# A change to a kernel

A Trainium2 kernel in raw Bass for eight cores. Each change is traced through the code before it is run; then its result is given, and at the end why.

## The inputs

From the reference program:

~~~python
D_MODEL = 2048
BATCH = 4
SEQ = 2048
DEPTH = 1
DEC_BATCH = 128
DEC_SEQ = 8
PAST_LEN = 16384
CHUNK = 128
A_GROUPS = 4
A_GROUP_DIM = 256
A_WIDTH = A_GROUPS * A_GROUP_DIM
R_HEADS = 8
R_QK_DIM = 128
R_V_DIM = 256
R_QK_WIDTH = R_HEADS * R_QK_DIM
R_V_WIDTH = R_HEADS * R_V_DIM
R_CHUNK = 128
N_MEM = 256
M_HEADS = 4
M_HEAD_DIM = 256
M_WIDTH = M_HEADS * M_HEAD_DIM
N_BRANCH = 3
D_FF = -(-8 * D_MODEL // (3 * 256)) * 256
ALPHA = (2.0 * DEPTH) ** 0.25
BETA = (8.0 * DEPTH) ** -0.25
ROPE_BASE = 10000.0
LN_EPS = 1e-5
OFF_AU = N_BRANCH * D_MODEL
OFF_AV = OFF_AU + A_WIDTH
OFF_RQ = OFF_AV + A_WIDTH
OFF_RK = OFF_RQ + R_QK_WIDTH
OFF_RV = OFF_RK + R_QK_WIDTH
OFF_RG = OFF_RV + R_V_WIDTH
OFF_MQ = OFF_RG + R_V_WIDTH
IN_WIDTH = OFF_MQ + M_WIDTH
def setup_inputs(seed: int = 0) -> dict:
    key = jax.random.key(seed)
    ks = jax.random.split(key, 32)
    f32 = jnp.float32
    def nrm(k, shape, scale):
        return jax.random.normal(k, shape, f32) * scale
    L = DEPTH
    return {
        'x_prompt': nrm(ks[0], (BATCH, SEQ, D_MODEL), 1.0),
        'x_sample': nrm(ks[1], (DEC_BATCH, DEC_SEQ, D_MODEL), 1.0),
        'mem_prompt': nrm(ks[2], (BATCH, N_MEM, D_MODEL), 1.0),
        'state_ret': nrm(ks[3], (L, DEC_BATCH, R_HEADS, R_QK_DIM, R_V_DIM), 0.1),
        'cache_mem_k': nrm(ks[4], (L, DEC_BATCH, N_MEM, M_HEADS, M_HEAD_DIM), 1.0),
        'cache_mem_v': nrm(ks[5], (L, DEC_BATCH, N_MEM, M_HEADS, M_HEAD_DIM), 1.0),
        'w_in': nrm(ks[6], (L, D_MODEL, IN_WIDTH), D_MODEL ** -0.5),
        'sgu_ln_g': 1.0 + nrm(ks[7], (L, A_GROUPS, A_GROUP_DIM), 0.02),
        'sgu_ln_b': nrm(ks[8], (L, A_GROUPS, A_GROUP_DIM), 0.02),
        'sgu_w': nrm(ks[9], (L, A_GROUPS, CHUNK, CHUNK), CHUNK ** -0.5),
        'sgu_b': 1.0 + nrm(ks[10], (L, A_GROUPS, CHUNK), 0.02),
        'w_proj_a': nrm(ks[11], (L, A_WIDTH, D_MODEL), BETA * A_WIDTH ** -0.5),
        'ret_gn_g': 1.0 + nrm(ks[12], (L, R_V_WIDTH), 0.02),
        'w_proj_b': nrm(ks[13], (L, R_V_WIDTH, D_MODEL), BETA * R_V_WIDTH ** -0.5),
        'w_mem_k': nrm(ks[14], (L, D_MODEL, M_WIDTH), D_MODEL ** -0.5),
        'w_mem_v': nrm(ks[15], (L, D_MODEL, M_WIDTH), D_MODEL ** -0.5),
        'w_proj_c': nrm(ks[16], (L, M_WIDTH, D_MODEL), BETA * M_WIDTH ** -0.5),
        'w_out': nrm(ks[17], (L, D_MODEL, D_MODEL), BETA * D_MODEL ** -0.5),
        'ln1_g': 1.0 + nrm(ks[18], (L, D_MODEL), 0.02),
        'ln1_b': nrm(ks[19], (L, D_MODEL), 0.02),
        'w_ffn_gate': nrm(ks[20], (L, D_MODEL, D_FF), D_MODEL ** -0.5),
        'w_ffn_up': nrm(ks[21], (L, D_MODEL, D_FF), D_MODEL ** -0.5),
        'w_ffn_down': nrm(ks[22], (L, D_FF, D_MODEL), BETA * D_FF ** -0.5),
        'ln2_g': 1.0 + nrm(ks[23], (L, D_MODEL), 0.02),
        'ln2_b': nrm(ks[24], (L, D_MODEL), 0.02),
    }
~~~

## The kernel

This version passes the check below. Parts that the changes do not touch are left out, as marked.

~~~python
import contextlib
import math
import numpy as np
import concourse.bass as bass
import concourse.mybir as mybir
from concourse.bass_utils import run_bass_kernel_spmd
F32 = mybir.dt.float32
BF16 = mybir.dt.bfloat16
AF = mybir.ActivationFunctionType
ALU = mybir.AluOpType
AX = mybir.AxisListType
D = 2048
NPRE = 8
NOWN = 8
NT = NOWN + 1
# ... lines 16 to 26 left out
EPS = 1e-5
ARENA_WORDS = 53200
TG = [(0, 512), (512, 512), (1024, 128)]
class Signal:
# ... lines 31 to 38 left out
    def now(self):
        return self.sem, self.n
class Banks:
    def __init__(self, tiles, ids, where, held):
        self.tiles, self.ids, self.where, self.held, self.i = tiles, ids, where, held, 0
    def take(self, t, what, key, freed):
        b = self.ids[self.i % len(self.ids)]
        self.i += 1
        if b in self.held:
            signal, at = self.held[b]
            t.wait_ge(*signal[at])
        self.held[b] = freed
        self.where[(what,) + key] = b
        return self.tiles[b]
def build_program(counts, where):
    nc = bass.Bass("TRN2", target_bir_lowering=False)
    def din(name, shape):
        return nc.dram_tensor(name, list(shape), F32, kind="ExternalInput").ap()
    def dout(name, shape):
        return nc.dram_tensor(name, list(shape), F32, kind="ExternalOutput").ap()
# ... lines 59 to 63 left out
    state = din("state", [8, 128, 16, 256])
# ... lines 65 to 67 left out
    w_av = din("w_av", [128, 16, 1024])
# ... lines 69 to 74 left out
    w_fd = din("w_fd", [11, 4, 128, 4, 512])
    sgu_wT = din("sgu_wT", [128, 2, 4, 128])
    sgu_bb = din("sgu_bb", [1, 2 * 4 * 128])
# ... lines 78 to 84 stand in the diff
    st_p = dout("st_p", [8, 128, 256])
    mk_o = dout("mk_o", [256, 1024])
    mv_o = dout("mv_o", [256, 1024])
    st_s = dout("st_s", [8, 128, 16, 256])
# ... lines 89 to 93 left out
    with contextlib.ExitStack() as es:
# ... lines 95 to 97 left out
        def sig(name, by=1):
            return Signal(es.enter_context(nc.semaphore(name)), counts.setdefault(name, {}), by)
        def landing(name, n=1):
            return [sig("%s_in%d" % (name, i), 16) for i in range(n)]
        def banks(ids):
            return Banks(ps, ids, where, held)
        def bank(what, *key):
            return ps[where.get((what,) + key, 0)]
        def f32(a, n):
# ... lines 107 to 114 stand in the diff
        X0, B0_, T0, R0 = 1264, 10480, 19696, 21744
        xT = bf(X0, 9216).rearrange("p (i k n) -> p i k n", i=NT, k=16)
        bT = bf(B0_, 9216).rearrange("p (k n) -> p k n", k=16)
        Tall = f32(T0, 2048).rearrange("p (h e) -> p h e", h=8)
# ... lines 119 to 122 left out
        kf0 = [f32(q0 + i * 128, 128) for i in range(2)]
        t10, t20 = f32(q0 + 256, 128), f32(q0 + 384, 128)
# ... lines 125 to 168 stand in the diff
        vp = bf(34544, 1024).rearrange("p (t n) -> p t n", t=2)
        memT = bf(37616, 2048).rearrange("p (k m) -> p k m", k=16)
# ... lines 171 to 198 left out
        cs_in, cb_in, cfp_in, cfo_in = (sig(n, 16) for n in ("cs_in", "cb_in", "cfp_in", "cfo_in"))
        xp_in, xo_in = landing("xp", NPRE), landing("xo", NT)
        wkv_in = landing("wkv", 2)
# ... lines 202 to 213 stand in the diff
            sig(n) for n in ("va_mm", "z_mm", "u_mm", "va_act", "u_act", "a_dve"))
        mem_in, wkp_in, mst_out, wq_in = sig("mem_in", 16), landing("wkp", 2), landing("mst", 2), landing("wq", 3)
        c_pe, c_act, c_dve = sig("c_pe"), sig("c_act"), sig("c_dve")
# ... lines 217 to 219 left out
        m_pe, m_act, m_dve = sig("m_pe"), sig("m_act"), sig("m_dve")
        ln_in, wo_in, xres_in = sig("ln_in", 16), landing("wo", 4), landing("xres", 3)
        o_pe, o_act, o_dve, o_pool, y_out = sig("o_pe"), sig("o_act"), sig("o_dve"), sig("o_pool"), sig("y_out", 16)
# ... lines 223 to 242 stand in the diff
            held.clear()
            ring = banks(range(8))
# ... lines 245 to 249 left out
            ring_a, ring_d = banks(range(4)), banks(range(4, 8))
            pre_items = [(h, i) for h in range(8) for i in range(NPRE)]
            for step in range(len(pre_items) + 1):
# ... lines 253 to 263 left out
                if step:
# ... lines 265 to 267 left out
                    p = ring_d.take(t, "d0", (h, i), (t0_up, (h, i)))
# ... lines 269 to 309 stand in the diff
                if it:
                    (h, i), j = it, nth(*it)
                    t.wait_ge(*b_dve["sm", h, i])
                    t.wait_ge(*v_ev[it])
                    p = ring_o.take(t, "o", it, (b_dve, ("on",) + it))
                    t.matmul(p[:, 0:256], scm[j % 3], v_b[j % 5], start=True, stop=False)
# ... lines 316 to 343 stand in the diff
                    i = step
                    for n in range(2):
                        p = ring.take(t, "va", (i, n), (va_act, ("g", i, n)))
# ... lines 347 to 350 left out
                if step:
# ... lines 352 to 355 left out
                    for hf in range(2):
# ... lines 357 to 361 left out
                        x.then_inc(*z_mm(i, hf))
# ... lines 363 to 495 left out
        def act_program(a):
            def copy(dst, src):
                return a.activation(dst, src, AF.Copy)
            a.wait_ge(*cs_in[0])
            for j in range(64):
# ... lines 501 to 504 left out
                a.activation(kf0[j % 2], bank("kv0", h, i)[:, 0:128], AF.Copy, scale=kscale[:, h:h + 1]).then_inc(*kf0_ev(h, i))
                if j >= 3:
                    a.wait_ge(*d0_mm[(j - 3) // 8, (j - 3) % 8])
                copy(vb0[j % 3], bank("kv0", h, i)[:, 128:384]).then_inc(*vb0_ev(h, i))
            a.wait_ge(*t0_up[7, 7])
            def cast_state(h, i):
                c = h * 8 + i
# ... lines 512 to 576 stand in the diff
                    if i >= 2:
                        a.wait_ge(*va_act["vb", i - 2])
                    a.activation(vg[i % 2][:, n * 512:(n + 1) * 512], bank("va", i, n), AF.Gelu_apprx_tanh).then_inc(*va_act("g", i, n))
                a.wait_ge(*a_dve["var", i])
                a.activation(atm, atm, AF.Sqrt).then_inc(*va_act("sq", i))
# ... lines 582 to 584 left out
                copy(vlb[i % 3], vg[i % 2]).then_inc(*va_act("vb", i))
            for c in range(8):
                for gi, (o, n) in enumerate(TG):
# ... lines 588 to 591 left out
                    a.activation(ug[j % 2][:, 0:n], bank("u", c, gi)[:, 0:n], AF.Gelu_apprx_tanh).then_inc(*u_act(c, gi))
            a.wait_ge(*a_dve["a", 7, 2])
            for j in range(4):
                for mt in range(2):
# ... lines 596 to 598 left out
                    copy(mst[j % 2][:, mt, :], bank("mkv", j, mt)).then_inc(*c_act("ms", j, mt))
# ... lines 600 to 671 left out
        def dve_program(v):
            step_ = vstep
            def rotary(dst, src, nqk, cos, sin, t1, t2, signal, *key):
                cs_ = cos.to_broadcast([128, nqk, 128])
                sa = sin[:, :, 0:64].to_broadcast([128, nqk, 64])
                sb = sin[:, :, 64:128].to_broadcast([128, nqk, 64])
                v.tensor_tensor(t1, src, cs_, ALU.mult)
                v.tensor_tensor(t2[:, :, 0:64], src[:, :, 64:128], sa, ALU.mult)
                v.tensor_tensor(t2[:, :, 64:128], src[:, :, 0:64], sb, ALU.mult).then_inc(*step_())
                v.wait_ge(*step_.now())
                v.tensor_tensor(dst, t1, t2, ALU.add).then_inc(*signal(*key))
            v.memset(Tall, 0.0).then_inc(*step_())
            v.wait_ge(*step_.now())
            v.wait_ge(*cfp_in["s"])
            one = lambda x: x.rearrange("p (j d) -> p j d", j=1)
            for step in range(65):
# ... lines 688 to 696 left out
                if step:
# ... lines 698 to 701 left out
                    v.scalar_tensor_tensor(Tall[:, h, :], Tall[:, h, :], decay(h, 128), bank("d0", h, i)[:, 0:256],
                                           ALU.mult, ALU.add).then_inc(*t0_up(h, i))
# ... lines 704 to 733 stand in the diff
                    v.wait_ge(*sc_mm[it])
                    if j >= 3:
# ... lines 736 to 798 stand in the diff
                                ).then_inc(*a_dve(*(("wsb",) if w else ("wsb0",))))
            for step in range(NT + 1):
                if step < NT:
# ... lines 802 to 808 left out
                    y.then_inc(*step_())
                    v.wait_ge(*step_.now())
                    for q in range(4):
                        y = v.bn_aggr(amv[:, q, :], ast[:, q, :])
                    y.then_inc(*step_())
                    v.wait_ge(*step_.now())
                    v.tensor_scalar(atm, amv[:, :, 1], EPS, None, ALU.add).then_inc(*a_dve("var", i))
                    v.wait_ge(*va_act["sq", i])
                    v.reciprocal(ars, atm).then_inc(*step_())
                    v.wait_ge(*step_.now())
# ... lines 819 to 906 left out
            v.tensor_copy(cT[:, 4:8, 1024:1152], bank("cs", 1).rearrange("p (k n) -> p k n", k=4)).then_inc(*c_dve("cs", 1))
# ... lines 908 to 936 left out
                v.tensor_scalar(ls[:, 26:27], ls[:, 25:26], EPS, None, ALU.add).then_inc(*o_dve("var", *at))
# ... lines 938 to 960 left out
            for g in range(NG):
                if g >= 2:
                    v.wait_ge(*f_pe["d", g - 2, 3, 8])
                for cl in range(GC):
                    c = g * GC + cl
                    for gi, (o, n) in enumerate(TG):
                        v.wait_ge(*f_act["s", c, gi])
                        v.wait_ge(*f_pe["u", c, gi])
                        v.tensor_tensor(hT[g % 2][:, cl, o:o + n], sgt[(c * 3 + gi) % 3][:, 0:n], bank("fu", c, gi)[:, 0:n],
                                        ALU.mult).then_inc(*f_dve("h", c, gi))
                order = [(n, i) for n in range(4) for i in range(NT)]
                for n, i in (order if g < NG - 1 else sorted(order, key=lambda z: z[1])):
# ... lines 973 to 975 left out
                    v.tensor_tensor(y, y, bank("d", g, n, i), ALU.add).then_inc(*f_dve("d", g, n, i))
# ... lines 977 to 979 left out
        def pool_program(g):
            def x_pre_tile(i):
                g.dma_start(out=xP[:, i, :, :], in_=xT_pre[i]).then_inc(*xp_in[i](0))
            def x_own_tile(i):
                g.dma_start(out=xT[:, i, :, :], in_=xT_own[i]).then_inc(*xo_in[i](0))
            def head_kv(h):
                g.dma_start(out=wkv[h % 2], in_=w_ret[h, :, :, 128:512]).then_inc(*wkv_in[h % 2](h))
            def head_all(h):
                g.dma_start(out=wh[h % 2], in_=w_ret[h]).then_inc(*wh_in[h % 2](h))
# ... lines 989 to 991 left out
                x_pre_tile(i)
# ... lines 993 to 1011 stand in the diff
                g.dma_start(out=wu[c % 3], in_=w_au[c]).then_inc(*wu_in[c % 3](c))
# ... lines 1013 to 1044 left out
            def add_bias(at):
                j = at[1]
                g.wait_ge(*o_dve[("g",) + at])
                g.tensor_tensor(R[j], R[j], LNT[:, 2048:4096], ALU.add).then_inc(*o_pool("b", *at))
# ... lines 1049 to 1063 left out
                add_bias(("f", i))
        def sp_program(s):
# ... lines 1066 to 1094 stand in the diff
                s.wait_ge(*c_act["ms", j, 1])
                s.dma_start(out=(mv_o if j >= 2 else mk_o)[:, (j % 2) * 512:(j % 2 + 1) * 512].rearrange("(t p) n -> p t n", p=128),
                            in_=mst[j % 2]).then_inc(*mst_out[j % 2](j))
            s.wait_ge(*m_pe["c", 15, 2])
            s.dma_start(out=LNT, in_=vec_ln[0:1, 0:4096].partition_broadcast(128)).then_inc(*ln_in("o"))
# ... lines 1100 to 1105 left out
            s.dma_start(out=LNT, in_=vec_ln[0:1, 4096:8192].partition_broadcast(128)).then_inc(*ln_in("f"))
            for i in range(NT):
                s.wait_ge(*o_pool["b", "f", i])
# ... lines 1109 to 1115 stand in the diff
        @block.tensor
        def _(t):
            pe_program(t)
        @block.scalar
        def _(a):
            act_program(a)
        @block.vector
        def _(v):
            dve_program(v)
        @block.gpsimd
        def _(g):
            pool_program(g)
        @block.sync
        def _(s):
            sp_program(s)
    return nc
def _core_consts(half):
# ... lines 1133 to 1136 left out
    cos2 = np.zeros((128, 17, 128), f32)
    sin2 = np.zeros((128, 17, 128), f32)
    for ti in range(17):
# ... lines 1140 to 1149 left out
        cos2[:, ti, 64:] = c
        sin2[:, ti, :64] = -s
# ... lines 1152 to 1167 stand in the diff
    maskT_p = (i >= j).astype(f32)
    maskT_s = ((i >= j) & (i // 8 == j // 8)).astype(f32)
    bm = (np.arange(128)[None, :] // 8 == np.arange(16)[:, None]).astype(f32)
    blockmask = np.broadcast_to(bm.reshape(1, 16 * 128), (128, 16 * 128))
# ... lines 1172 to 1174 left out
def kernel(x_prompt, x_sample, mem_prompt, state_ret, cache_mem_k, cache_mem_v,
# ... lines 1176 to 1244 left out
    st_s = np.zeros((1, 128, 8, 128, 256), f32)
# ... lines 1246 to 1259 left out
~~~

## The check

Each version is built for the chip and then run in the instruction-level simulator with its race detector on. The run must end, and the outputs must be finite and agree with the reference within bounds. A version can fail by a data race, a semaphore race, a deadlock, NaN or inf, wrong values, a read of memory that it has not written, or a refusal by the build. The simulator fills memory that was never written with NaN and refuses most reads of bytes that still belong to an earlier tile. The race detector takes semaphore waits and drains, with what follows from them, as order. Queue order serves between TensorE's matmuls and transposes, except in the row-tile case below; on another engine it does not order a compute instruction's write after an earlier compute instruction's read, whatever the distance. It also counts as data races, when nothing orders them, two engines on one PSUM bank and 32-partition quadrant, reads included; two matmuls from different row tiles of one tiling mode into one bank and quadrant; and two Pool instructions in which different Q7 cores both read or both write the same 16 partitions, the cores being counted from each operand's start partition. A wait on an engine's compute instruction covers its earlier compute instructions. Most reads of SBUF or PSUM bytes last written under another tensor's name are refused, padding included.

## Change 1, to the kernel above

~~~diff
--- before.py
+++ after.py
@@ -78,7 +78,7 @@
     vec_a = din("vec_a", [1, 2 * 1024])
     vec_g = din("vec_g", [1, 2048])
     vec_ln = din("vec_ln", [1, 4 * 2048])
-    cst_f = din("cst_f", [128, 17 * 128 * 2 + 16 + 16 + 16])
+    cst_f = din("cst_f", [128, 17 * 128 * 2 + 16 + 32 + 16])
     cst_b = din("cst_b", [128, 128 * 3 + 16 * 128])
     y_own = dout("y_own", [NOWN * 128, D])
     y_smp = dout("y_smp", [128, D])
@@ -107,8 +107,8 @@
             return arena[:, a:a + n]
         def bf(a, n):
             return arena[:, a:a + n].bitcast(BF16)
-        cs = f32(0, 48)
-        qscale, kscale, rowmask = cs[:, 0:16], cs[:, 16:32], cs[:, 32:48]
+        cs = f32(53136, 64)
+        epsq, kscale, rowmask = cs[:, 0:16], cs[:, 16:40], cs[:, 48:64]
         cb = bf(48, 1216)
         ident, maskT_p, maskT_s = cb[:, 0:128], cb[:, 128:256], cb[:, 256:384]
         blockmask = cb[:, 384:384 + 2048].rearrange("p (b i) -> p b i", b=16)
@@ -125,44 +125,43 @@
         kb0 = [bf(q0 + 512 + i * 64, 64) for i in range(3)]
         vb0 = [bf(q0 + 704 + i * 128, 128) for i in range(3)]
         CFO = f32(R0, 2304).rearrange("p (w t d) -> p w t d", w=2, t=9)
-        s0 = f32(R0 + 2304, 4096).rearrange("p (b e) -> p b e", b=16)
         wh = [bf(R0 + 17408 + i * 6144, 6144).rearrange("p (k n) -> p k n", k=16) for i in range(2)]
         gng = [f32(R0 + 29696 + i * 256, 256) for i in range(2)]
-        at = [R0 + 6400]
+        s0 = [f32(a, 2048).rearrange("p (b e) -> p b e", b=8) for a in (R0 + 2304, R0 + 4352, R0 + 6400)]
+        at = [R0 + 8448]
         def place(n):
             at[0] += n
             return at[0] - n
-        qk_f = [f32(place(256), 256).rearrange("p (j d) -> p j d", j=2) for _ in range(2)]
         t1_f = f32(place(256), 256).rearrange("p (j d) -> p j d", j=2)
         t2_f = f32(place(256), 256).rearrange("p (j d) -> p j d", j=2)
         qk_b = [bf(place(128), 128).rearrange("p (j d) -> p j d", j=2) for _ in range(5)]
         qkT = [bf(place(128), 128).rearrange("p (j d) -> p j d", j=2) for _ in range(4)]
         v_b = [bf(place(128), 128) for _ in range(5)]
+        v_s = bf(place(128), 128)
         scm = [bf(place(64), 64) for _ in range(3)]
         S_bf = [bf(place(128), 128) for _ in range(2)]
-        sg_f = [f32(place(256), 256) for _ in range(NT)]
-        gst = [f32(place(12), 12) for _ in range(2)]
-        on_f = f32(place(256), 256)
+        sg_f = [f32(place(256), 256) for _ in range(5)]
+        gst = [f32(place(12), 12) for _ in range(3)]
+        on_f = [f32(R0 + 30208 + i * 256, 256) for i in range(2)]
         bg_b = [bf(place(128), 128) for _ in range(3)]
         qmk = bf(place(1024), 1024).rearrange("p (b i) -> p b i", b=16)
         kmk = bf(place(1024), 1024).rearrange("p (b d) -> p b d", b=16)
         s0bf = bf(place(2048), 2048).rearrange("p (b e) -> p b e", b=16)
-        stmp = f32(place(512), 512).rearrange("p (b e) -> p b e", b=2)
         assert at[0] <= R0 + 17408, at[0] - R0
         aT = bf(19696, 4608).rearrange("p (k n) -> p k n", k=8)
-        WV = bf(24304, 8192).rearrange("p (k n) -> p k n", k=16)
-        LNA = f32(32496, 2048)
-        BSB = f32(34544, 1024).rearrange("p (w g i) -> p w g i", w=2, g=4)
-        WSF = f32(35568, 1024).rearrange("p (w g i) -> p w g i", w=2, g=4)
-        WSB = bf(36592, 512).rearrange("p (w g i) -> p w g i", w=2, g=4)
-        zT = f32(37104, 9216).rearrange("p (k n) -> p k n", k=8)
-        vg = [f32(46320 + i * 1024, 1024) for i in range(2)]
-        vlb = [bf(48368 + i * 512, 512) for i in range(3)]
-        ast = f32(49904, 24).rearrange("p (g s) -> p g s", g=4)
-        amv = f32(49928, 8).rearrange("p (g s) -> p g s", g=4)
-        atm, ars = f32(49936, 4), f32(49940, 4)
-        wu = [bf(50032 + i * 1024, 1024).rearrange("p (k n) -> p k n", k=16) for i in range(3)]
-        ug = [f32(24304 + i * 512, 512) for i in range(2)]
+        WV = bf(R0 + 17408, 8192).rearrange("p (k n) -> p k n", k=16)
+        LNA = f32(33520, 2048)
+        BSB = f32(35568, 1024).rearrange("p (w g i) -> p w g i", w=2, g=4)
+        WSF = f32(36592, 1024).rearrange("p (w g i) -> p w g i", w=2, g=4)
+        WSB = bf(37616, 512).rearrange("p (w g i) -> p w g i", w=2, g=4)
+        zT = f32(24304, 9216).rearrange("p (k n) -> p k n", k=8)
+        vg = [f32(47344 + i * 1024, 1024) for i in range(2)]
+        vlb = [bf(49392 + i * 512, 512) for i in range(3)]
+        ast = f32(50928, 24).rearrange("p (g s) -> p g s", g=4)
+        amv = f32(50952, 8).rearrange("p (g s) -> p g s", g=4)
+        atm, ars = f32(50960, 4), f32(50964, 4)
+        wu = [bf(a, 1024).rearrange("p (k n) -> p k n", k=16) for a in (38128, 51008, 52032)]
+        ug = [f32(R0 + 17408 + i * 512, 512) for i in range(2)]
         cT = bf(24304, 4608).rearrange("p (k n) -> p k n", k=8)
         qmT = bf(28912, 4608).rearrange("p (k n) -> p k n", k=8)
         kTp = bf(33520, 1024).rearrange("p (k m) -> p k m", k=8)
@@ -202,12 +201,12 @@
         kv0_mm, kf0_ev, vb0_ev, rot0, d0_mm, t0_up = (
             sig(n) for n in ("kv0_mm", "kf0_ev", "vb0_ev", "rot0", "d0_mm", "t0_up"))
         wh_in, gng_in = landing("wh", 2), landing("gng", 2)
-        s0_in, s0_out, tall_out = sig("s0_in", 16), sig("s0_out", 16), sig("tall_out", 16)
-        g_mm, qkv_mm, qk_tr, sc_mm, o_mm, dT_mm, bg_tr, ds_mm = (
-            sig(n) for n in ("g_mm", "qkv_mm", "qk_tr", "sc_mm", "o_mm", "dT_mm", "bg_tr", "ds_mm"))
-        g_silu, qk_ev, v_ev, qkT_act, S_cast, rstd_act, bT_act, s0_cast, s0_new = (
-            sig(n) for n in ("g_silu", "qk_ev", "v_ev", "qkT_act", "S_cast", "rstd_act", "bT_act", "s0_cast", "s0_new"))
-        b_dve = sig("b_dve")
+        s0_in, s0_out, tall_out = landing("s0", 3), [sig("s0_out%d" % i, 16) for i in range(3)], sig("tall_out", 16)
+        vg_mm, qk_mm, qk_tr, sc_mm, o_mm, dT_mm, bg_tr, ds_mm = (
+            sig(n) for n in ("vg_mm", "qk_mm", "qk_tr", "sc_mm", "o_mm", "dT_mm", "bg_tr", "ds_mm"))
+        g_silu, v_ev, qkT_act, S_cast, bT_act, s0_cast = (
+            sig(n) for n in ("g_silu", "v_ev", "qkT_act", "S_cast", "bT_act", "s0_cast"))
+        b_dve, b_pool = sig("b_dve"), sig("b_pool")
         wv_in, atab_in, wu_in = sig("wv_in", 16), sig("atab_in", 16), landing("wu", 3)
         cvs_out = sig("cvs_out", 16)
         va_mm, z_mm, u_mm, va_act, u_act, a_dve = (
@@ -223,20 +222,24 @@
         wgu_in, wd_in = landing("wgu", 6), landing("wd", 4)
         f_pe, f_act, f_dve = sig("f_pe"), sig("f_act"), sig("f_dve")
         block = es.enter_context(nc.Block())
-        b_items = [(h, i) for h in range(8) for i in range(NT)]
-        def head_at(step):
-            return step // NT if step % NT == 3 and step // NT < 8 else None
+        b_items = [(h, i) for h in range(8) for i in [NOWN] + list(range(NOWN))]
         def item(step, lag):
             return b_items[step - lag] if 0 <= step - lag < len(b_items) else None
         def nth(h, i):
-            return h * NT + i
+            return h * NT + (i + 1) % NT
         def decay(h, n):
             return math.exp(n * math.log1p(-(2.0 ** (-5.0 - h))))
         def by_act(h, i):
-            return nth(h, i) % 2 == 0
+            return True
+        def ds_item(step):
+            h, bp = step // NT, step % NT - 1
+            return (h, bp) if h < 8 and bp >= 0 else None
+        def s0_of(h, bp):
+            return s0[(2 * h + bp // 4) % 3][:, (bp % 4) * 2:(bp % 4) * 2 + 2, :]
+        B_STEPS = len(b_items) + 5
         m_groups = (("g0", (4, 5)), ("a", (0,)), ("g1", (6, 7)), ("b", (1, 2)), ("g2", (8, 9)), ("c", (3,)))
         def pe_use(h, i):
-            return ds_mm[h, 7] if i == NOWN else dT_mm[h, i]
+            return o_mm[h, i] if i == NOWN else dT_mm[h, i]
         def o_of_cast(c):
             return o_mm[c // 8, c % 8]
         def pe_program(t):
@@ -269,41 +272,24 @@
                     j = h * NPRE + i
                     t.matmul(p[:, 0:256], kb0[j % 3], vb0[j % 3], start=True, stop=True).then_inc(*d0_mm(h, i))
             t.wait_ge(*cb_in[0])
-            ring_a, ring_t, ring_o, ring_dt, ring_ds = (
-                banks((0, 1)), banks((2, 3, 4)), banks((5, 6)), banks((7,)), banks((7, 5, 6)))
-            for step in range(len(b_items) + 4):
-                h = head_at(step)
-                if h is not None:
-                    for i in range(NT):
-                        if h == 0:
-                            t.wait_ge(*xo_in[i][0])
-                        p = ring_a.take(t, "g", (h, i), (g_silu, (h, i)))
-                        for k in range(16):
-                            x = t.matmul(p[:, 0:256], xT[:, i, k, :], wh[h % 2][:, k, 512:768],
-                                         start=k == 0, stop=k == 15)
-                        x.then_inc(*g_mm(h, i))
+            ring_qk, ring_vg, ring_t, ring_o, ring_ds = (
+                banks((0, 1)), banks((2,)), banks((3, 4)), banks((5, 6)), banks((7,)))
+            for step in range(B_STEPS):
                 it = item(step, 0)
                 if it:
                     h, i = it
                     if h == 0:
                         t.wait_ge(*xo_in[i][0])
-                    if i == 0:
+                    if i == NOWN:
                         t.wait_ge(*wh_in[h % 2][h])
-                    p = ring_a.take(t, "qkv", it, (v_ev, it))
+                    p = ring_qk.take(t, "qk", it, (b_dve, ("rot",) + it))
                     for k in range(16):
-                        x = t.matmul(p, xT[:, i, k, :], wh[h % 2][:, k, 0:512], start=k == 0, stop=k == 15)
-                    x.then_inc(*qkv_mm(h, i))
-                it = item(step, 1)
+                        x = t.matmul(p[:, 0:256], xT[:, i, k, :], wh[h % 2][:, k, 0:256], start=k == 0, stop=k == 15)
+                    x.then_inc(*qk_mm(h, i))
+                it = item(step, 2)
                 if it:
                     j = nth(*it)
-                    t.wait_ge(*b_dve[("rot",) + it])
-                    p = ring_t.take(t, "qkT", it, (qkT_act, it) if by_act(*it) else (b_dve, ("qkT",) + it)).bitcast(BF16)
-                    t.transpose(p[:, 0:128], qk_b[j % 5][:, 0, :], ident)
-                    t.transpose(p[:, 128:256], qk_b[j % 5][:, 1, :], ident).then_inc(*qk_tr(*it))
-                it = item(step, 2)
-                if it:
-                    j = nth(*it)
-                    t.wait_ge(*(qkT_act[it] if by_act(*it) else b_dve[("qkT",) + it]))
+                    t.wait_ge(*qkT_act[it])
                     p = ring_t.take(t, "sc", it, (b_dve, ("sm",) + it))
                     t.matmul(p[:, 0:128], qkT[j % 4][:, 1, :], qkT[j % 4][:, 0, :], start=True, stop=True).then_inc(*sc_mm(*it))
                 it = item(step, 3)
@@ -316,28 +302,43 @@
                     if i < NOWN:
                         t.wait_ge(*S_cast[it])
                         t.matmul(p[:, 0:256], qkT[j % 4][:, 0, :], S_bf[(h * 8 + i) % 2], start=False, stop=True).then_inc(*o_mm(*it))
-                        p = ring_dt.take(t, "dT", it, (b_dve, ("T",) + it))
-                        t.matmul(p[:, 0:256], qk_b[j % 5][:, 1, :], v_b[j % 5], start=True, stop=True).then_inc(*dT_mm(*it))
+                        t.matmul(p[:, 256:512], qk_b[j % 5][:, 1, :], v_b[j % 5], start=True, stop=True).then_inc(*dT_mm(*it))
                     else:
-                        t.wait_ge(*b_dve["qmk", h])
-                        t.wait_ge(*s0_cast[h])
+                        t.wait_ge(*b_pool["qmk", h])
+                        t.wait_ge(*s0_cast[h, 1])
                         for b in range(16):
                             x = t.matmul(p[:, 0:256], qmk[:, b, :], s0bf[:, b, :], start=False, stop=b == 15)
                         x.then_inc(*o_mm(*it))
-                it = item(step, 4)
+                it = item(step, 0)
+                if it:
+                    h, i = it
+                    p = ring_vg.take(t, "vg", it, (g_silu, it))
+                    for k in range(16):
+                        x = t.matmul(p, xT[:, i, k, :], wh[h % 2][:, k, 256:768], start=k == 0, stop=k == 15)
+                    x.then_inc(*vg_mm(h, i))
+                it = item(step, 1)
+                if it:
+                    j = nth(*it)
+                    t.wait_ge(*b_dve[("rot",) + it])
+                    p = ring_t.take(t, "qkT", it, (qkT_act, it)).bitcast(BF16)
+                    t.transpose(p[:, 0:128], qk_b[j % 5][:, 0, :], ident)
+                    t.transpose(p[:, 128:256], qk_b[j % 5][:, 1, :], ident).then_inc(*qk_tr(*it))
+                it = item(step, 5)
                 if it:
                     (h, i), j = it, nth(*it)
                     t.wait_ge(*b_dve["bg", h, i])
-                    p = ring_t.take(t, "bgT", it, (bT_act, it) if by_act(*it) else (b_dve, ("bT",) + it)).bitcast(BF16)
+                    p = ring_t.take(t, "bgT", it, (bT_act, it)).bitcast(BF16)
                     t.transpose(p[:, 0:128], bg_b[j % 3][:, 0:128], ident)
                     t.transpose(p[:, 128:256], bg_b[j % 3][:, 128:256], ident).then_inc(*bg_tr(*it))
-                    if i == NOWN:
-                        t.wait_ge(*b_dve["kmk", h])
-                        for bp in range(8):
-                            p = ring_ds.take(t, "ds", (h, bp), (b_dve, ("stmp", h, bp)))
-                            for q in range(2):
-                                x = t.matmul(p[:, q * 256:(q + 1) * 256], kmk[:, bp * 2 + q, :], v_b[j % 5], start=True, stop=True)
-                            x.then_inc(*ds_mm(h, bp))
+                it = ds_item(step)
+                if it:
+                    h, bp = it
+                    if bp == 0:
+                        t.wait_ge(*b_pool["kmk", h])
+                    p = ring_ds.take(t, "ds", it, (b_dve, ("s0",) + it))
+                    for q in range(2):
+                        x = t.matmul(p[:, q * 256:(q + 1) * 256], kmk[:, bp * 2 + q, :], v_s, start=True, stop=True)
+                    x.then_inc(*ds_mm(*it))
             t.wait_ge(*wv_in[1])
             for step in range(NT + 1):
                 if step < NT:
@@ -512,65 +513,61 @@
                 if c >= 2:
                     a.wait_ge(*o_of_cast(c - 2))
                 a.activation(S_bf[c % 2], Tall[:, h, :], AF.Copy, scale=decay(h, 128)).then_inc(*S_cast(h, i))
-            for step in range(len(b_items) + 4):
-                h = head_at(step)
-                if h is not None:
-                    cast_state(h, 0)
-                    for i in range(NT):
-                        a.wait_ge(*g_mm[h, i])
-                        if h:
-                            a.wait_ge(*b_dve["bg", h - 1, i])
-                        a.activation(sg_f[i], bank("g", h, i)[:, 0:256], AF.Silu).then_inc(*g_silu(h, i))
+            def cast_s0(h, hf):
+                a.wait_ge(*s0_in[(2 * h + hf) % 3][h, hf])
+                if h:
+                    a.wait_ge(*o_mm[h - 1, NOWN])
+                copy(s0bf[:, hf * 8:hf * 8 + 8, :], s0[(2 * h + hf) % 3]).then_inc(*s0_cast(h, hf))
+            cast_s0(0, 0)
+            for step in range(B_STEPS):
                 it = item(step, 0)
                 if it:
                     (h, i), j = it, nth(*it)
-                    p = bank("qkv", h, i)
+                    p = bank("vg", h, i)
                     row = (8 if i == NOWN else 0) + h
-                    a.wait_ge(*qkv_mm[it])
-                    if j >= 2:
-                        a.wait_ge(*b_dve[("rot",) + b_items[j - 2]])
-                    a.activation(qk_f[j % 2][:, 0, :], p[:, 0:128], AF.Copy, scale=qscale[:, row:row + 1])
-                    a.activation(qk_f[j % 2][:, 1, :], p[:, 128:256], AF.Copy, scale=kscale[:, row:row + 1]).then_inc(*qk_ev(*it))
+                    a.wait_ge(*vg_mm[it])
                     if j >= 5:
                         a.wait_ge(*pe_use(*b_items[j - 5]))
-                    copy(v_b[j % 5], p[:, 256:512]).then_inc(*v_ev(*it))
+                    a.activation(v_b[j % 5], p[:, 0:256], AF.Copy, scale=kscale[:, row:row + 1]).then_inc(*v_ev(*it))
+                    if i == NOWN:
+                        if h:
+                            a.wait_ge(*ds_mm[h - 1, 7])
+                        a.activation(v_s, p[:, 0:256], AF.Copy, scale=kscale[:, 16 + h:17 + h])
+                    if j >= 5:
+                        a.wait_ge(*b_dve[("on",) + b_items[j - 5]])
+                    a.activation(sg_f[j % 5], p[:, 256:512], AF.Silu).then_inc(*g_silu(h, i))
+                    if i == 1:
+                        cast_state(h, 0)
+                    if i == NOWN:
+                        cast_s0(h, 1)
+                    if i == NOWN - 1 and h < 7:
+                        cast_s0(h + 1, 0)
                 it = item(step, 1)
-                if it and by_act(*it):
+                if it:
                     j = nth(*it)
                     a.wait_ge(*qk_tr[it])
                     if j >= 4:
                         a.wait_ge(*o_mm[b_items[j - 4]])
+                    if it[1] == 3:
+                        a.wait_ge(*b_pool["qmk", it[0]])
                     copy(qkT[j % 4], bank("qkT", *it).bitcast(BF16)[:, 0:256].rearrange("p (j d) -> p j d", j=2)).then_inc(*qkT_act(*it))
-                it = item(step, 2)
-                if it and it[1] == NOWN:
-                    h = it[0]
-                    a.wait_ge(*s0_in[h])
-                    if h:
-                        a.wait_ge(*o_mm[h - 1, NOWN])
-                    copy(s0bf, s0).then_inc(*s0_cast(h))
                 it = item(step, 3)
                 if it:
-                    (h, i), j = it, nth(*it)
+                    h, i = it
                     if i < NOWN:
                         a.wait_ge(*b_dve["T", h, i])
                         if i < NOWN - 1:
                             cast_state(h, i + 1)
                         else:
                             a.activation(Tall[:, h, :], Tall[:, h, :], AF.Copy, scale=decay(h, 128)).then_inc(*S_cast(h, NOWN))
-                    a.wait_ge(*b_dve["var", h, i])
-                    a.activation(gst[j % 2][:, 9:10], gst[j % 2][:, 8:9], AF.Sqrt).then_inc(*rstd_act(*it))
-                it = item(step, 4)
+                it = item(step, 5)
                 if it:
                     h, i = it
-                    if by_act(*it):
-                        a.wait_ge(*bg_tr[it])
-                        copy(bT[:, 2 * h:2 * h + 2, i * 128:(i + 1) * 128],
-                             bank("bgT", *it).bitcast(BF16)[:, 0:256].rearrange("p (j d) -> p j d", j=2)).then_inc(*bT_act(*it))
-                    if i == NOWN:
-                        for bp in range(8):
-                            a.wait_ge(*b_dve["stmp", h, bp])
-                            a.activation(s0[:, bp * 2:bp * 2 + 2, :], stmp, AF.Copy, scale=decay(h, 8)).then_inc(*s0_new(h, bp))
-            a.wait_ge(*s0_out[7])
+                    a.wait_ge(*bg_tr[it])
+                    copy(bT[:, 2 * h:2 * h + 2, i * 128:(i + 1) * 128],
+                         bank("bgT", *it).bitcast(BF16)[:, 0:256].rearrange("p (j d) -> p j d", j=2)).then_inc(*bT_act(*it))
+            a.wait_ge(*s0_out[0][7, 1])
+            a.wait_ge(*s0_out[2][7, 0])
             for i in range(NT):
                 for n in range(2):
                     a.wait_ge(*va_mm[i, n])
@@ -704,30 +701,35 @@
             v.wait_ge(*cb_in[0])
             v.wait_ge(*vb0_ev[7, 7])
             v.wait_ge(*cfo_in["s"])
-            for step in range(len(b_items) + 4):
-                h = head_at(step)
-                if h is not None:
-                    v.wait_ge(*gng_in[h % 2][h])
-                    for i in range(NT):
-                        v.wait_ge(*g_silu[h, i])
-                        v.tensor_tensor(sg_f[i], sg_f[i], gng[h % 2], ALU.mult).then_inc(*b_dve("sg", h, i))
+            for step in range(B_STEPS):
+                it = item(step, 4)
+                if it:
+                    (h, i), j = it, nth(*it)
+                    g = gst[j % 3]
+                    if i == NOWN:
+                        v.wait_ge(*gng_in[h % 2][h])
+                    v.wait_ge(*b_pool["rstd", h, i])
+                    v.wait_ge(*g_silu[it])
+                    if j >= 2:
+                        v.wait_ge(*b_dve[("bg",) + b_items[j - 2]])
+                    v.scalar_tensor_tensor(on_f[j % 2], bank("o", h, i)[:, 0:256], g[:, 6:7], sg_f[j % 5],
+                                           ALU.subtract, ALU.mult).then_inc(*b_dve("on", h, i))
+                    v.wait_ge(*b_dve["on", h, i])
+                    if j >= 3:
+                        v.wait_ge(*bg_tr[b_items[j - 3]])
+                    v.scalar_tensor_tensor(bg_b[j % 3], on_f[j % 2], g[:, 8:9], gng[h % 2], ALU.mult, ALU.mult).then_inc(*b_dve("bg", h, i))
                 it = item(step, 0)
                 if it:
                     (h, i), j = it, nth(*it)
-                    v.wait_ge(*qk_ev[it])
+                    v.wait_ge(*qk_mm[it])
                     if j:
                         v.wait_ge(*b_dve[("rot",) + b_items[j - 1]])
                     if j >= 5:
                         v.wait_ge(*pe_use(*b_items[j - 5]))
-                    rotary(qk_b[j % 5], qk_f[j % 2], 2, CFO[:, 0, i:i + 1, :], CFO[:, 1, i:i + 1, :], t1_f, t2_f, b_dve, "rot", h, i)
-                it = item(step, 1)
-                if it and not by_act(*it):
-                    j = nth(*it)
-                    v.wait_ge(*qk_tr[it])
-                    if j >= 4:
-                        v.wait_ge(*o_mm[b_items[j - 4]])
-                    v.tensor_copy(qkT[j % 4], bank("qkT", *it).bitcast(BF16)[:, 0:256].rearrange("p (j d) -> p j d", j=2)
-                                  ).then_inc(*b_dve("qkT", *it))
+                    if i == 4:
+                        v.wait_ge(*b_pool["kmk", h])
+                    rotary(qk_b[j % 5], bank("qk", h, i)[:, 0:256].rearrange("p (j d) -> p j d", j=2), 2,
+                           CFO[:, 0, i:i + 1, :], CFO[:, 1, i:i + 1, :], t1_f, t2_f, b_dve, "rot", h, i)
                 it = item(step, 2)
                 if it:
                     (h, i), j = it, nth(*it)
@@ -736,63 +738,31 @@
                         v.wait_ge(*o_mm[b_items[j - 3]])
                     v.tensor_tensor(scm[j % 3], bank("sc", h, i)[:, 0:128], maskT_s if i == NOWN else maskT_p,
                                     ALU.mult).then_inc(*b_dve("sm", h, i))
-                    if i == NOWN:
-                        v.wait_ge(*(qkT_act[it] if by_act(*it) else b_dve[("qkT",) + it]))
-                        if h:
-                            v.wait_ge(*o_mm[h - 1, NOWN])
-                        v.tensor_tensor(qmk, qkT[j % 4][:, 0:1, :].to_broadcast([128, 16, 128]), blockmask, ALU.mult
-                                        ).then_inc(*b_dve("qmk", h))
                 it = item(step, 3)
                 if it:
                     (h, i), j = it, nth(*it)
-                    g = gst[j % 2]
-                    p = bank("o", h, i)[:, 0:256]
+                    g = gst[j % 3]
                     if i < NOWN:
                         v.wait_ge(*dT_mm[it])
                         v.wait_ge(*S_cast[it])
-                        v.scalar_tensor_tensor(Tall[:, h, :], Tall[:, h, :], decay(h, 128), bank("dT", h, i)[:, 0:256],
+                        v.scalar_tensor_tensor(Tall[:, h, :], Tall[:, h, :], decay(h, 128), bank("o", h, i)[:, 256:512],
                                                ALU.mult, ALU.add).then_inc(*b_dve("T", h, i))
                     v.wait_ge(*o_mm[it])
-                    if j >= 2:
-                        v.wait_ge(*b_dve[("on",) + b_items[j - 2]])
-                    v.bn_stats(g[:, 0:6], p).then_inc(*step_())
+                    if j >= 3:
+                        v.wait_ge(*b_dve[("bg",) + b_items[j - 3]])
+                    v.bn_stats(g[:, 0:6], bank("o", h, i)[:, 0:256]).then_inc(*step_())
                     v.wait_ge(*step_.now())
-                    v.bn_aggr(g[:, 6:8], g[:, 0:6]).then_inc(*step_())
-                    v.wait_ge(*step_.now())
-                    v.tensor_scalar(g[:, 8:9], g[:, 7:8], EPS, None, ALU.add).then_inc(*b_dve("var", h, i))
-                    v.wait_ge(*rstd_act[it])
-                    v.reciprocal(g[:, 10:11], g[:, 9:10]).then_inc(*step_())
-                    v.wait_ge(*step_.now())
-                    if j:
-                        v.wait_ge(*b_dve[("bg",) + b_items[j - 1]])
-                    v.tensor_scalar(on_f, p, g[:, 6:7], g[:, 10:11], ALU.subtract, ALU.mult).then_inc(*b_dve("on", h, i))
-                    v.wait_ge(*b_dve["on", h, i])
-                    v.wait_ge(*b_dve["sg", h, i])
-                    if j >= 3:
-                        v.wait_ge(*bg_tr[b_items[j - 3]])
-                    v.tensor_tensor(bg_b[j % 3], on_f, sg_f[i], ALU.mult).then_inc(*b_dve("bg", h, i))
-                it = item(step, 4)
-                if it:
-                    (h, i), j = it, nth(*it)
-                    if not by_act(*it):
-                        v.wait_ge(*bg_tr[it])
-                        v.tensor_copy(bT[:, 2 * h:2 * h + 2, i * 128:(i + 1) * 128],
-                                      bank("bgT", *it).bitcast(BF16)[:, 0:256].rearrange("p (j d) -> p j d", j=2)
-                                      ).then_inc(*b_dve("bT", *it))
-                    if i == NOWN:
-                        if h:
-                            v.wait_ge(*ds_mm[h - 1, 7])
-                        v.tensor_tensor(kmk, qk_b[j % 5][:, 1:2, :].to_broadcast([128, 16, 128]),
-                                        rowmask.unsqueeze(2).to_broadcast([128, 16, 128]), ALU.mult).then_inc(*b_dve("kmk", h))
-                        for bp in range(8):
-                            v.wait_ge(*ds_mm[h, bp])
-                            if bp or h:
-                                v.wait_ge(*(s0_new[h, bp - 1] if bp else s0_new[h - 1, 7]))
-                            if bp == 0:
-                                v.wait_ge(*s0_in[h])
-                            v.tensor_tensor(stmp, bank("ds", h, bp).rearrange("p (b e) -> p b e", b=2),
-                                            s0[:, bp * 2:bp * 2 + 2, :], ALU.add).then_inc(*b_dve("stmp", h, bp))
-            v.wait_ge(*s0_out[7])
+                    v.bn_aggr(g[:, 6:8], g[:, 0:6]).then_inc(*b_dve("var", h, i))
+                it = ds_item(step)
+                if it:
+                    h, bp = it
+                    v.wait_ge(*ds_mm[it])
+                    v.wait_ge(*s0_cast[h, 1])
+                    x = s0_of(h, bp)
+                    v.scalar_tensor_tensor(x, x, decay(h, 8), bank("ds", h, bp).rearrange("p (b e) -> p b e", b=2),
+                                           ALU.mult, ALU.add).then_inc(*b_dve("s0", h, bp))
+            v.wait_ge(*s0_out[0][7, 1])
+            v.wait_ge(*s0_out[2][7, 0])
             v.wait_ge(*atab_in["w"])
             for w, mask in enumerate((maskT_p, maskT_s)):
                 v.tensor_tensor(WSB[:, w, :, :], WSF[:, w, :, :], mask.unsqueeze(1).to_broadcast([128, 4, 128]), ALU.mult
@@ -993,19 +963,46 @@
             head_kv(1)
             g.dma_start(out=cb, in_=cst_b[:, :]).then_inc(*cb_in(0))
             for h in range(2, 8):
-                x_own_tile(h - 2)
+                x_own_tile((h - 3) % NT)
                 g.wait_ge(*kv0_mm[h - 2, 7])
                 head_kv(h)
             head_all(0)
-            for i in range(6, NT):
+            for i in range(5, NOWN):
                 x_own_tile(i)
             head_all(1)
-            for h in range(2, 8):
-                g.wait_ge(*qkv_mm[h - 2, 8])
-                head_all(h)
-            g.wait_ge(*s0_out[7])
-            for q in range(2):
-                g.dma_start(out=WV[:, 8 * q:8 * q + 8, :], in_=w_av[:, 8 * q:8 * q + 8, :]).then_inc(*wv_in(q))
+            for step in range(B_STEPS):
+                it = item(step, 0)
+                if it and it[1] == NOWN:
+                    h, j = it[0], nth(*it)
+                    g.wait_ge(*b_dve["rot", h, NOWN])
+                    if h:
+                        g.wait_ge(*ds_mm[h - 1, 7])
+                    g.tensor_tensor(kmk, qk_b[j % 5][:, 1:2, :].to_broadcast([128, 16, 128]),
+                                    rowmask.unsqueeze(2).to_broadcast([128, 16, 128]), ALU.mult).then_inc(*b_pool("kmk", h))
+                if it and it[1] == NOWN - 1:
+                    h = it[0]
+                    g.wait_ge(*vg_mm[it])
+                    if h < 6:
+                        head_all(h + 2)
+                    else:
+                        k0, k1 = ((0, 12), (12, 16))[h - 6]
+                        g.dma_start(out=WV[:, k0:k1, :], in_=w_av[:, k0:k1, :]).then_inc(*wv_in(h - 6))
+                it = item(step, 1)
+                if it and it[1] == NOWN:
+                    h, j = it[0], nth(*it)
+                    g.wait_ge(*qkT_act[it])
+                    if h:
+                        g.wait_ge(*o_mm[h - 1, NOWN])
+                    g.tensor_tensor(qmk, qkT[j % 4][:, 0:1, :].to_broadcast([128, 16, 128]), blockmask, ALU.mult).then_inc(*b_pool("qmk", h))
+                it = item(step, 3)
+                if it:
+                    (h, i), j = it, nth(*it)
+                    row = (8 if i == NOWN else 0) + h
+                    q = gst[j % 3]
+                    g.wait_ge(*b_dve["var", h, i])
+                    g.tensor_scalar(q[:, 8:9], q[:, 7:8], epsq[:, row:row + 1], -0.5, ALU.add, ALU.pow).then_inc(*b_pool("rstd", h, i))
+            g.wait_ge(*s0_out[0][7, 1])
+            g.wait_ge(*s0_out[2][7, 0])
             for c in range(8):
                 if c >= 3:
                     g.wait_ge(*u_mm[c - 3, 2])
@@ -1066,29 +1063,41 @@
             o0 = 2 * 17 * 128
             cos_ = cst_f[:, 0:17 * 128].rearrange("p (t d) -> p t d", t=17)
             sin_ = cst_f[:, 17 * 128:o0].rearrange("p (t d) -> p t d", t=17)
-            s.dma_start(out=cs, in_=cst_f[:, o0:o0 + 48]).then_inc(*cs_in(0))
+            s.dma_start(out=cs, in_=cst_f[:, o0:o0 + 64]).then_inc(*cs_in(0))
             s.dma_start(out=CFP[:, 0, :, :], in_=cos_[:, 0:8, :]).then_inc(*cfp_in("c"))
             s.dma_start(out=CFP[:, 1, :, :], in_=sin_[:, 0:8, :]).then_inc(*cfp_in("s"))
             s.wait_ge(*kv0_mm[7, 7])
             s.dma_start(out=CFO[:, 0, :, :], in_=cos_[:, 8:17, :]).then_inc(*cfo_in("c"))
             s.dma_start(out=CFO[:, 1, :, :], in_=sin_[:, 8:17, :]).then_inc(*cfo_in("s"))
-            for h in range(8):
+            def s0_load(n):
+                if n >= 3:
+                    s.wait_ge(*s0_out[n % 3][(n - 3) // 2, (n - 3) % 2])
+                h, hf = n // 2, n % 2
+                s.dma_start(out=s0[n % 3], in_=state[h, :, hf * 8:hf * 8 + 8, :]).then_inc(*s0_in[n % 3](h, hf))
+            def gain_load(h):
                 if h >= 2:
-                    s.wait_ge(*b_dve["sg", h - 2, 8])
+                    s.wait_ge(*b_dve["bg", h - 2, NOWN - 1])
                 s.dma_start(out=gng[h % 2], in_=vec_g[0:1, h * 256:(h + 1) * 256].partition_broadcast(128)).then_inc(*gng_in[h % 2](h))
-                if h:
-                    s.wait_ge(*s0_new[h - 1, 7])
-                    s.dma_start(out=st_s[h - 1], in_=s0).then_inc(*s0_out(h - 1))
-                    s.wait_ge(*s0_out[h - 1])
-                s.dma_start(out=s0, in_=state[h]).then_inc(*s0_in(h))
-            s.wait_ge(*s0_new[7, 7])
-            s.dma_start(out=st_s[7], in_=s0).then_inc(*s0_out(7))
+            s0_load(0)
+            s0_load(1)
+            gain_load(0)
+            gain_load(1)
+            s0_load(2)
+            for n in range(16):
+                h, hf = n // 2, n % 2
+                s.wait_ge(*b_dve["s0", h, hf * 4 + 3])
+                s.dma_start(out=st_s[h, :, hf * 8:hf * 8 + 8, :], in_=s0[n % 3]).then_inc(*s0_out[n % 3](h, hf))
+                if n + 3 < 16:
+                    s0_load(n + 3)
+                if hf and 1 <= h < 7:
+                    gain_load(h + 1)
             s.wait_ge(*S_cast[7, NOWN])
             s.dma_start(out=st_p.rearrange("h d e -> d h e"), in_=Tall).then_inc(*tall_out(0))
-            s.wait_ge(*s0_out[7])
+            s.wait_ge(*s0_out[0][7, 1])
+            s.wait_ge(*s0_out[2][7, 0])
             s.dma_start(out=LNA, in_=vec_a[0:1, :].partition_broadcast(128)).then_inc(*atab_in("l"))
-            s.dma_start(out=f32(34544, 1024), in_=sgu_bb[0:1, :].partition_broadcast(128)).then_inc(*atab_in("b"))
-            s.dma_start(out=f32(35568, 1024), in_=sgu_wT.rearrange("j w g i -> j (w g i)")).then_inc(*atab_in("w"))
+            s.dma_start(out=f32(35568, 1024), in_=sgu_bb[0:1, :].partition_broadcast(128)).then_inc(*atab_in("b"))
+            s.dma_start(out=f32(36592, 1024), in_=sgu_wT.rearrange("j w g i -> j (w g i)")).then_inc(*atab_in("w"))
             s.wait_ge(*a_dve["ln", 8])
             s.dma_start(out=cv_s[:, :], in_=vg[0]).then_inc(*cvs_out(0))
             for j in range(4):
@@ -1109,7 +1118,8 @@
                 s.dma_start(out=yrows(i), in_=R[i]).then_inc(*y_out(i))
             s.wait_ge(*y_out.now())
             s.wait_ge(*tall_out.now())
-            s.wait_ge(*s0_out.now())
+            for q in s0_out:
+                s.wait_ge(*q.now())
             s.wait_ge(*cvs_out.now())
             for q in mst_out:
                 s.wait_ge(*q.now())
@@ -1152,16 +1162,17 @@
         sin2[:, ti, 64:] = s
     hh = np.arange(8, dtype=np.float64)
     lg = np.log1p(-(2.0 ** (-5.0 - hh)))
-    qs = np.zeros((128, 16), f32)
-    ks = np.zeros((128, 16), f32)
+    eq = np.zeros((128, 16), f32)
+    ks = np.zeros((128, 32), f32)
     ip = p.astype(np.float64)
     isq = (p % 8).astype(np.float64)
-    qs[:, 0:8] = np.exp((ip[:, None] + 1.0) * lg[None, :])
+    eq[:, 0:8] = 1e-5 * np.exp(-2.0 * (ip[:, None] + 1.0) * lg[None, :])
+    eq[:, 8:16] = 1e-5 * np.exp(-2.0 * (isq[:, None] + 1.0) * lg[None, :])
     ks[:, 0:8] = np.exp(-(ip[:, None] + 1.0) * lg[None, :]) * (128.0 ** -0.5)
-    qs[:, 8:16] = np.exp((isq[:, None] + 1.0) * lg[None, :])
     ks[:, 8:16] = np.exp(-(isq[:, None] + 1.0) * lg[None, :]) * (128.0 ** -0.5)
+    ks[:, 16:24] = np.exp((7.0 - isq[:, None]) * lg[None, :]) * (128.0 ** -0.5)
     rowmask = (p[:, None] // 8 == np.arange(16)[None, :]).astype(f32)
-    cst_f = np.concatenate([cos2.reshape(128, -1), sin2.reshape(128, -1), qs, ks, rowmask], axis=1).astype(f32)
+    cst_f = np.concatenate([cos2.reshape(128, -1), sin2.reshape(128, -1), eq, ks, rowmask], axis=1).astype(f32)
     ident = np.eye(128, dtype=f32)
     j = p[:, None]
     i = p[None, :]
~~~

### Trace

1. The hunks in order:
- `cst_f`, `cs`: moved to word 53136 and widened to 64; `qscale` gives way to `epsq`.
- Phase-B arena: `s0` becomes three half buffers, `v_s` is new, `on_f` moves to R0+30208, `sg_f` and `gst` are resized.
- Phase-A arena: `WV`, `zT`, `vg`, `wu`, `ug` and the tables move.
- Semaphores: `vg_mm`, `qk_mm`, `b_pool`, and `s0_in`/`s0_out` times three.
- Item order: the sample tile (i = 8) comes first in each head; `ds_item`, `s0_of` and `B_STEPS` (77) are added.
- PE: banks 0,1 qk; 2 vg; 3,4 transposes and scores; 5,6 o and dT; 7 ds.
- ACT: casts of `s0`, v scaling, gate. DVE: rotary from PSUM, norm, in-place `s0` update. Pool: kmk, qmk, pow, weight loads. SP: `s0` traffic. Host constants follow.

2. Space. `place` starts at R0+8448. The sizes are 512 + 640 + 512 + 640 + 128 + 192 + 256 + 1280 + 36 + 384 + 1024 + 1024 + 2048 = 8676, so it ends at R0+17124, below R0+17408, and the assert holds. `cs` ends at 53136+64 = 53200, exactly `ARENA_WORDS`. `wu[2]` ends at 53056, below `cs`. This closes.

3. PE ring order. Does any step wait on a later one? qk item j at step j waits for rot(j-2), which DVE issues at step j-2. The o item j at step j+3 waits for "on" of j-2, at DVE step j+2, which needs rstd from Pool after var at DVE step j+1. vg of step s waits for `g_silu` of s-1, whose ACT turn needs "on" of s-6, at DVE step s-2. For (1,8), j=9: ds bp=0 at step 10 waits for kmk, which needs rot of j=9 and `ds_mm[0,7]` from PE step 8. No cycle appears.

4. Is `v_s` written before ds reads it? ACT writes it before `g_silu(h, NOWN)`. PE at step 9h+1 takes bank 2 for vg, waiting for that `g_silu`, and only then issues ds bp=0. The rewrite waits for `ds_mm[h-1,7]`. This closes on both sides.

5. `s0` slots. n = 2h+hf uses slot n%3. `s0_load(n)` waits for `s0_out` of n-3. `cast_s0` waits for the landing, and the in-place update waits for `s0_cast[h,1]`, which comes after both halves were cast. The s0 for n=2 is loaded before the loop and n=3 after store 0. Each slot semaphore has one DMA in flight at a time. Inside phase B this closes.

6. PSUM. In banks 5 and 6, dT goes into columns 256:512 with `start=True` after the o group has stopped, so the cleared bits no longer matter to o. DVE reads T after `dT_mm` and o after `o_mm`; the next take waits for "on". DVE's rotary reads bank qk after `qk_mm`, one PSUM input per instruction. `scalar_tensor_tensor` for `on_f` has one PSUM tensor. The bank uses close.

7. kmk and qmk on Pool read `qk_b` and `qkT` in SBUF. DVE's rotary at i==4 (j+5) waits for `b_pool["kmk", h]`, and ACT's copy at i==3 (j+4) waits for qmk. Neither Pool operand is in PSUM. The `gst` slot is rewritten after bg(j-3), which follows rstd(j-3). This closes. The Trainium skill does not say whether Pool takes `ALU.pow`.

8. `WV`: k rows are 512 words, so 0:12 is 6144 words, exactly `wh[0]` (39152 to 45296); 12:16 lies in `wh[1]`. The loads follow `vg_mm[6,7]` and `vg_mm[7,7]`, and PE order covers the qk reads. PE waits for the full count `wv_in[1]`. This closes.

9. New phase-A overlaps with the end of phase B. `gng[1]` = R0+29696+256 = 51440+256, words 51696 to 51952. `on_f[0]` = 51952 to 52208, `on_f[1]` = 52208 to 52464. `wu[1]` = 51008 to 52032, `wu[2]` = 52032 to 53056. So `wu[1]` covers `gng[1]` and `wu[2]` covers `on_f[1]`. Do the loads of c=1 and c=2 wait for DVE's last use?

10. The last DVE use is item (7,7): j = 7·9+8 = 71. Its norm is lag 4, step 75: `on_f[71 % 3...]` is indexed by j%2, so `on_f[1]`; it writes that, then reads it together with `gng[7 % 2]` = `gng[1]` for "bg".

11. Pool's side: at step 74 (lag 3) it waits for `b_dve["var", 7, 7]`, issued by DVE at step 74, and runs the pow that increments rstd(7,7). Its steps 75 and 76 issue nothing. It then waits for `s0_out[0][7, 1]` and `s0_out[2][7, 0]`. Those stores follow `b_dve["s0", 7, 7]` and `["s0", 7, 3]`; `ds_item` gives (7,7) at step 71 and (7,3) at step 67. Both precede DVE step 75.

12. In the c loop only `c >= 3` waits, and the `wu` DMA is the next line. So the loads of c=1 and c=2 are issued knowing DVE only up to var(7,7). DVE's step 75 starts after rstd(7,7), an increment Pool has already made. No edge runs from bg(7,7) back to Pool. The DMA into `wu[1]` is unordered with the read of `gng[1]`; the DMA into `wu[2]` is unordered with the write and read of `on_f[1]`. This is a data race on every schedule.

13. A second place: the last `s0[1]` store is n=13, key (6,1) on `s0_out[1]`. No engine waits for it until SP's closing loop; n=16 would have been its reload. `s0[1]` is 26096 to 28144, inside `zT` (24304 to 33520). The waits before phase A name slots 0 and 2 only, and the Trainium skill's DMA page says completion is not FIFO per issuing engine. The `zT` writer's lines are left out, so this one is not shown.

14. Values: v carries kscale, and dropping the q scale is matched by `epsq` = 1e-5 divided by the squared scale, under a norm that cancels row scale. The sample state uses exponent 7-isq with decay(h, 8). These agree.

15. Ranking: no build refusal or deadlock is visible. The unguarded `wu[1]` and `wu[2]` loads against DVE's last norm are certain as unordered accesses; the `s0[1]` store against `zT` is not shown. The forecast is a data race.

Verdict before the run: it fails with a data race (chance of passing: 4 in 100).

### Result

The version was refused by the build.

~~~text
AssertionError: tensor_scalar on nc.gpsimd: op0=add and op1=pow must each be one of bypass, add, subtract, mult, max, min, is_equal, is_gt, is_ge, is_le, is_lt, the Pool engine's TENSOR_SCALAR op set (neuron-cc: NCC_IXCG966 "Instruction engine check failed (Pool)"; a bit-vector op pair is a Vector-engine-only form there, NCC_IBIR766). not_equal and the bit-vector ops run on nc.vector.tensor_scalar; divide, pow, mod and abs_max on neither engine's tensor_scalar
  line 1246, in kernel: build_program(counts, where)
  line 1135, in build_program: @block.gpsimd
  line 1137, in _: pool_program(g)
  line 1003, in pool_program: g.tensor_scalar(q[:, 8:9], q[:, 7:8], epsq[:, row:row + 1], -0.5, ALU.add, ALU.pow).then_inc(*b_pool("rstd", h, i))
~~~

## Trying a fix

The message refuses `op1=pow` in the `g.tensor_scalar` that makes `rstd`: Pool accepts `add` there, but `pow` runs on neither engine's `tensor_scalar`. The change set this off by replacing the Sqrt and reciprocal with that line. This repair supplies both again: Pool keeps `add` with `epsq`, ACT takes the root, DVE inverts it at lag 4. Moving the line to DVE would be refused too.

Steps 11 and 12 hold: `wu[1]` and `wu[2]` need a wait for `bg` of (7,7). `LNA`, 33520 to 35568, also covers `sg_f[1]` (33328 to 33584), `gst[2]` and `bg_b[2]`, still read by DVE step 75 and PE step 76, so SP must wait for `bg_tr`. A race of the store (6,1) from `s0[1]` with `zT` is not shown; waits on `s0_out[1]` are added all the same.

~~~diff
--- before.py
+++ after.py
@@ -205,6 +205,6 @@
         vg_mm, qk_mm, qk_tr, sc_mm, o_mm, dT_mm, bg_tr, ds_mm = (
             sig(n) for n in ("vg_mm", "qk_mm", "qk_tr", "sc_mm", "o_mm", "dT_mm", "bg_tr", "ds_mm"))
-        g_silu, v_ev, qkT_act, S_cast, bT_act, s0_cast = (
-            sig(n) for n in ("g_silu", "v_ev", "qkT_act", "S_cast", "bT_act", "s0_cast"))
+        g_silu, v_ev, qkT_act, S_cast, rstd_act, bT_act, s0_cast = (
+            sig(n) for n in ("g_silu", "v_ev", "qkT_act", "S_cast", "rstd_act", "bT_act", "s0_cast"))
         b_dve, b_pool = sig("b_dve"), sig("b_pool")
         wv_in, atab_in, wu_in = sig("wv_in", 16), sig("atab_in", 16), landing("wu", 3)
@@ -561,4 +561,7 @@
                         else:
                             a.activation(Tall[:, h, :], Tall[:, h, :], AF.Copy, scale=decay(h, 128)).then_inc(*S_cast(h, NOWN))
+                    q = gst[nth(h, i) % 3]
+                    a.wait_ge(*b_pool["rstd", h, i])
+                    a.activation(q[:, 9:10], q[:, 8:9], AF.Sqrt).then_inc(*rstd_act(h, i))
                 it = item(step, 5)
                 if it:
@@ -569,4 +572,5 @@
             a.wait_ge(*s0_out[0][7, 1])
             a.wait_ge(*s0_out[2][7, 0])
+            a.wait_ge(*s0_out[1][6, 1])
             for i in range(NT):
                 for n in range(2):
@@ -709,5 +713,7 @@
                     if i == NOWN:
                         v.wait_ge(*gng_in[h % 2][h])
-                    v.wait_ge(*b_pool["rstd", h, i])
+                    v.wait_ge(*rstd_act[it])
+                    v.reciprocal(g[:, 10:11], g[:, 9:10]).then_inc(*step_())
+                    v.wait_ge(*step_.now())
                     v.wait_ge(*g_silu[it])
                     if j >= 2:
@@ -718,5 +724,5 @@
                     if j >= 3:
                         v.wait_ge(*bg_tr[b_items[j - 3]])
-                    v.scalar_tensor_tensor(bg_b[j % 3], on_f[j % 2], g[:, 8:9], gng[h % 2], ALU.mult, ALU.mult).then_inc(*b_dve("bg", h, i))
+                    v.scalar_tensor_tensor(bg_b[j % 3], on_f[j % 2], g[:, 10:11], gng[h % 2], ALU.mult, ALU.mult).then_inc(*b_dve("bg", h, i))
                 it = item(step, 0)
                 if it:
@@ -764,4 +770,5 @@
             v.wait_ge(*s0_out[0][7, 1])
             v.wait_ge(*s0_out[2][7, 0])
+            v.wait_ge(*s0_out[1][6, 1])
             v.wait_ge(*atab_in["w"])
             for w, mask in enumerate((maskT_p, maskT_s)):
@@ -1001,7 +1008,8 @@
                     q = gst[j % 3]
                     g.wait_ge(*b_dve["var", h, i])
-                    g.tensor_scalar(q[:, 8:9], q[:, 7:8], epsq[:, row:row + 1], -0.5, ALU.add, ALU.pow).then_inc(*b_pool("rstd", h, i))
+                    g.tensor_scalar(q[:, 8:9], q[:, 7:8], epsq[:, row:row + 1], None, ALU.add).then_inc(*b_pool("rstd", h, i))
             g.wait_ge(*s0_out[0][7, 1])
             g.wait_ge(*s0_out[2][7, 0])
+            g.wait_ge(*b_dve["bg", 7, NOWN - 1])
             for c in range(8):
                 if c >= 3:
@@ -1096,4 +1104,5 @@
             s.wait_ge(*s0_out[0][7, 1])
             s.wait_ge(*s0_out[2][7, 0])
+            s.wait_ge(*bg_tr[7, NOWN - 1])
             s.dma_start(out=LNA, in_=vec_a[0:1, :].partition_broadcast(128)).then_inc(*atab_in("l"))
             s.dma_start(out=f32(35568, 1024), in_=sgu_bb[0:1, :].partition_broadcast(128)).then_inc(*atab_in("b"))
~~~

Only `add` remains in Pool's instruction, and columns 8, 9 and 10 of `gst` lie within its 12. ACT step s waits for Pool step s, which needs DVE and PE work of step s that never waits for that Sqrt; DVE inverts at step s+1, so no cycle appears. Reuse of `gst` after three items follows `bg`. The added waits close the arena overlaps. The main risk is a hidden overlap with left-out lines, in the start of phase B or the later phases. Chance of passing: 63 in 100.

The patched version passed the check.

The run confirms that the build takes Pool's `add` and that the values hold with ACT's `Sqrt` and DVE's `reciprocal`; the patched version was not run on a chip. The patch cures the fault but gives up Pool's one-instruction `rstd`. The waits on `bg`, `bg_tr` and `s0_out[1]` were not tested alone, and the last is a guess at the left-out `zT` lines. The `bg` wait also holds `wu[0]`; it could stand at `c == 1`.

## Why change 1 failed

The deciding rule comes from the message: each op of a Pool `tensor_scalar` must be in the set that it lists. The assertion is raised while `pool_program` is traced, at the first item reaching `item(step, 3)`, before any race could be judged. Before the change DVE's `tensor_scalar` did the `ALU.add` alone, and no printed line used `pow`.

On a chip. The build refuses this version, so no program exists and nothing reaches a chip.

The trace in hindsight. Step 15 went wrong, from a question that step 7 left open: whether Pool takes `ALU.pow`. Step 15 turned that open question into "no build refusal or deadlock is visible". The op pair was the only `pow` printed, on an engine that had not done this work before. The printed line showed it, but the op set is known from the message alone.

The race of steps 9 to 12 follows from the printed waits, but no run showed it, since the build stopped first. The trace missed that SP's `LNA` load stood behind the same two waits as Pool's `wu` loads, and that it overlaps buffers still in use at the end of phase B. The patched version orders both.

Step 13's doubt about the last `s0[1]` store stays unconfirmed: the patched version waits for that store. Step 10's `on_f[71 % 3...]` is a slip; the index is `j % 2`.

To carry over. When a change moves arithmetic to Pool, check every op of each new instruction against the set that this instruction form accepts on that engine. Where an op such as `pow` is refused, one repair keeps the accepted part there and gives the rest to the engines that did it before, with a signal for each hand-over.
